# A change to a kernel

A Trainium2 kernel in raw Bass for eight cores. Each change is traced through the code before it is run; then its result is given, and at the end why.

## The inputs

From the reference program:

~~~python
D_MODEL = 1024
BATCH = 8
SEQ = 4096
DEPTH = 2
D_MIX = D_MODEL
D_A = D_MIX // 2
D_B = D_MIX - D_A
CHUNK = 128
H_A = 4
HD_A = D_A // H_A
H_B = 4
HD_B = D_B // H_B
CONV_W = 31
D_FF = 4 * D_MODEL
IN_COLS = 2 * D_A + 2 * D_B
EPS = 1e-6
def setup_inputs(seed: int = 0) -> dict:
    key = jax.random.key(seed)
    ks = jax.random.split(key, 20)
    f32 = jnp.float32
    nrm = lambda k, shape, scale: jax.random.normal(k, shape, f32) * scale
    return {
        "x": jax.random.normal(ks[0], (BATCH, SEQ, D_MODEL), f32),
        "norm1_g": 1.0 + nrm(ks[1], (DEPTH, D_MODEL), 0.05),
        "w_in": nrm(ks[2], (DEPTH, D_MODEL, IN_COLS), D_MODEL ** -0.5),
        "sgu_ln_g": 1.0 + nrm(ks[3], (DEPTH, D_A), 0.05),
        "sgu_ln_b": nrm(ks[4], (DEPTH, D_A), 0.02),
        "sgu_w": nrm(ks[5], (DEPTH, H_A, CHUNK, CHUNK), CHUNK ** -0.5),
        "sgu_b": 1.0 + nrm(ks[6], (DEPTH, H_A, CHUNK), 0.1),
        "conv_w": nrm(ks[7], (DEPTH, CONV_W, D_B), CONV_W ** -0.5),
        "conv_b": nrm(ks[8], (DEPTH, D_B), 0.02),
        "conv_ln_g": 1.0 + nrm(ks[9], (DEPTH, D_B), 0.05),
        "conv_ln_b": nrm(ks[10], (DEPTH, D_B), 0.02),
        "w_out": nrm(ks[11], (DEPTH, D_MIX, D_MODEL), D_MIX ** -0.5),
        "norm2_g": 1.0 + nrm(ks[12], (DEPTH, D_MODEL), 0.05),
        "w_ff1": nrm(ks[13], (DEPTH, D_MODEL, D_FF), D_MODEL ** -0.5),
        "w_ff2": nrm(ks[14], (DEPTH, D_FF, D_MODEL), D_FF ** -0.5),
        "final_g": 1.0 + nrm(ks[15], (D_MODEL,), 0.05),
    }
~~~

## The kernel

This version passes the check below. Parts that the changes do not touch are left out, as marked.

~~~python
import numpy as np
from contextlib import ExitStack
import concourse.bass as bass
import concourse.mybir as mybir
from concourse.bass_utils import run_bass_kernel_spmd
F32 = mybir.dt.float32
BF16 = mybir.dt.bfloat16
AF = mybir.ActivationFunctionType
ALU = mybir.AluOpType
AX = mybir.AxisListType
D = 1024
T = 4096
TB = 1024
NB = T // TB
DFF = 4096
EPS = 1e-6
NSLOT = 8
KW = 31
PH = 4
NM = TB // PH
NQ = (KW - 1 + PH - 1) // PH + 1
HALO = NQ - 1
NS = NQ * PH
O_G1, O_G2, O_GF, O_SLG, O_SLB, O_CB, O_CG, O_CBE = 0, 16, 32, 40, 48, 56, 88, 120
NPV = 152
T_WS, T_BIAS, T_TAP = 0, 1024, 2048
NPT = 2048 + 32 * NS
LI = 2
SLOTS = 8
FILLS = [("wi", 2), ("wi", 3), ("wi", 1), ("wi", 0)] + [("tap", g) for g in range(4)] + [("wo", 0), ("wo", 1)]
SEVEN = FILLS[:]
# ... lines 32 to 35 left out
KEPT_NO = {f: k for k, f in enumerate(FILLS)}
V_BANK = (0, 1, 3, 1, 0, 1, 4, 5)
MEAN_BANK = (2, 0, 3, 3)
VAR_BANK = (2, 6)
U_BANK = ((2, 3), (3, 7), (7, 6), (0, 1))
SGU_BANK = ((1, 5), (4, 2), (5, 3), (2, 5))
OUT_BANK = (4, 0, 7, 6, 2, 1, 3)
def seven(i, q):
    return i >= LI and q > 0
def fills_of(i):
    return SEVEN if i >= LI else FILLS
ALL_FILLS = [(i, f) for i in range(LI * NB) for f in fills_of(i)]
PLACE = {key: n for n, key in enumerate(ALL_FILLS)}
def slot_of(i, *fill):
    return PLACE[(i, fill)] % SLOTS
# ... lines 51 to 61 left out
def fill_before(i, *fill):
    n = PLACE[(i, fill)] - SLOTS
    return ALL_FILLS[n] if n >= 0 else None
def slot_before(i, *fill):
    prior = fill_before(i, *fill)
    return done_with(*prior) if prior else None
def following(na, nb):
    out = [[] for _ in range(na)]
    ia = ib = 0
    while ia < na or ib < nb:
        if ib >= nb or (ia < na and ia * nb <= ib * na):
            ia += 1
        else:
            out[ia - 1].append(ib)
            ib += 1
    return out
class Counts:
    def __init__(self, nc, stack, known):
        self.nc, self.stack, self.known = nc, stack, known
        self.handle, self.value, self.now = {}, {}, {}
    def sem(self, kind):
        if kind not in self.handle:
            self.handle[kind] = self.stack.enter_context(self.nc.semaphore("s_" + kind))
        return self.handle[kind]
    def tick(self, kind, *key, by=1):
        self.value[kind] = self.value.get(kind, 0) + by
        self.now[(kind,) + key] = self.value[kind]
        return self.sem(kind), by
    def dma(self, kind, *key):
        return self.tick(kind, *key, by=16)
class Waits:
    def __init__(self, engine, counts):
        self.engine, self.counts, self.seen = engine, counts, {}
    def wait_ge(self, kind, *key):
        v = self.counts.known.get((kind,) + key)
        if v is None:
            assert not self.counts.known, (kind,) + key
            return
        if self.seen.get(kind, 0) < v:
            self.engine.wait_ge(self.counts.sem(kind), v)
            self.seen[kind] = v
def build_once(known):
    nc = bass.Bass("TRN2", target_bir_lowering=False)
    xT = nc.dram_tensor("xT", [D, T], F32, kind="ExternalInput").ap()
    w_in = nc.dram_tensor("w_in", [2 * D, 2048], F32, kind="ExternalInput").ap()
    w_out = nc.dram_tensor("w_out", [2 * D, D], F32, kind="ExternalInput").ap()
    w_ff1 = nc.dram_tensor("w_ff1", [2 * D, DFF], F32, kind="ExternalInput").ap()
    w_ff2 = nc.dram_tensor("w_ff2", [2 * DFF, D], F32, kind="ExternalInput").ap()
    pv_d = nc.dram_tensor("pv", [128, NPV], F32, kind="ExternalInput").ap()
    pt_d = nc.dram_tensor("pt", [128, NPT], F32, kind="ExternalInput").ap()
    outT = nc.dram_tensor("outT", [D, T], F32, kind="ExternalOutput").ap()
    tapd = nc.dram_tensor("tapd", [8, 128, 4096], BF16, kind="Internal").ap()
    spd = nc.dram_tensor("spd", [4, PH, 128, NM], BF16, kind="Internal").ap()
    gad = nc.dram_tensor("gad", [4, PH, 128, NM], BF16, kind="Internal").ap()
    wbd = nc.dram_tensor("wbd", [LI, len(FILLS), 128, 4096], BF16, kind="Internal").ap()
    ssd = nc.dram_tensor("ssd", [LI, 4, 2, 128, 4096], BF16, kind="Internal").ap()
    st = ExitStack()
    C = Counts(nc, st, known)
    def sb(name, shape, dt):
        return st.enter_context(nc.sbuf_tensor(name, shape, dt))
    X = sb("X", [128, 8, TB], F32)
    H = sb("H", [128, 8, TB], BF16)
    MIX = sb("MIX", [128, 8, TB], BF16)
    U = sb("U", [128, 4, TB], BF16)
    VN = sb("VN", [128, 8, 512], BF16)
    Fb = sb("F", [128, 2, 8, 512], BF16)
    GP = sb("GP", [128, 4, PH, HALO + NM], BF16)
    TAIL = sb("TAIL", [128, 2, 4, PH, HALO], BF16)
    SIG = sb("SIG", [128, 2, 512], F32)
    RT = sb("RT", [128, 2, 512], F32)
    SQ = sb("SQ", [128, 2, 1024], BF16)
    CS = sb("CS", [128, 2, NM], BF16)
    NSD = sb("NSD", [128, 2, 512], F32)
    W = sb("W", [128, SLOTS, 8, 512], BF16)
    TP8 = sb("TP8", [128, 32, 128], BF16)
    NSF = sb("NSF", [128, 512], F32)
    PV = sb("PV", [128, NPV], F32)
    TAPS = sb("TAPS", [128, 32, NS], BF16)
    MASK = sb("MASK", [128, 32], BF16)
    WM = sb("WM", [128, 8, 128], BF16)
    ADD = sb("ADD", [128, 8, 128], F32)
    ONESB = sb("ONESB", [128, 128], BF16)
    SEL = sb("SEL", [128, 128], BF16)
    ONESJ = sb("ONESJ", [128, 128], BF16)
    NEGJ = sb("NEGJ", [128, 128], BF16)
    CBS = sb("CBS", [128, 8], F32)
    CBC = sb("CBC", [128, 32], F32)
    ST = sb("ST", [128, 8, 6], F32)
    MV = sb("MV", [128, 8, 2], F32)
    SDV = sb("SDV", [128, 8], F32)
    RV = sb("RV", [128, 8], F32)
    EPSC = sb("EPSC", [128, 1], F32)
    WARM = sb("WARM", [128, 1], F32)
    PSA = st.enter_context(nc.psum_tensor("ps", [128, 4096], F32))
    def bank(b, n=1):
        return PSA[:, b * 512:(b + n) * 512]
# ... lines 158 to 162 left out
    PT = F_f32[:, 0:NPT]
    NJF = F_f32[:, NPT:NPT + 128]
    def gv(tc):
        return F_f32[:, tc * 512:(tc + 1) * 512]
    def cc_buf(gi):
        return (MIX_f32[:, 0:1024], MIX_f32[:, 1024:2048], SIGf, NSDf)[gi]
    def tsl(tt):
        return slice(tt * 512, (tt + 1) * 512)
    def chunks(ap):
        return ap.rearrange("p (c j m) -> p c j m", c=4, j=PH)
    def phases(ap):
        return ap.rearrange("p j (c m) -> p c j m", c=4)
    def mixv(kc, tt):
        return MIX[:, kc, :].rearrange("p (j m) -> p j m", j=PH)[:, :, tt * 128:(tt + 1) * 128]
    def pvc(off, i):
        return PV[:, off + i: off + i + 1]
    def xs(dc, tt):
        return X[:, dc, tsl(tt)]
    def ms(dc, tt):
        return MIX_f32[:, dc * 512:(dc + 1) * 512]
    def sqbuf(name, dc):
        return X2[:, dc, :] if name == "u" else VN[:, dc, :]
    def sqfirst(name):
        flat = (U if name == "u" else VN)[:].rearrange("p a b -> p (a b)")
        return flat[:, 0:1024].bitcast(F32)
    SQ_F32 = SQ[:].rearrange("p a b -> p (a b)").bitcast(F32)
    def sqpart(name, dc):
        return sqfirst(name) if dc == 0 else SQ_F32[:, (dc % 2) * 512:(dc % 2) * 512 + 512]
    def half(slot, k):
        return W[:, slot, 4 * k:4 * k + 4, :].rearrange("p a b -> p (a b)")
    VNf = VN[:].rearrange("p a b -> p (a b)")
    GPf = GP[:].rearrange("p a b c -> p (a b c)")
    def product(name):
        return (VNf[:, 0:2048], VNf[:, 2048:4096], GPf[:, 0:2048], GPf[:, 2048:4096])[name - 1]
    Uf32 = U[:].rearrange("p a b -> p (a b)").bitcast(F32)
    def part(name, j, q=0):
        if name == "rc" and q == 3:
            return Uf32[:, (j % 2) * 512:(j % 2) * 512 + 512]
        return {"p1": SQ_F32[:, (j % 2) * 512:(j % 2) * 512 + 512], "u2": SIG[:, j % 2, :], "u3": RT[:, j % 2, :],
                "rc": NSD[:, j % 2, :]}[name]
    def f_event(i, q, tt, hc):
        return ("fa" if seven(i, q) and (tt or hc >= 4) else "f", i, q, tt, hc)
    def added(i, n, tt):
        return tt == 1 if n == "n2" else n == "nf" or i % LI > 0
    NADD = 4
    def tapflat(slot):
        return W[:, slot, :, :].rearrange("p a b -> p (a b)")
    def mean_ap(gi):
        return RT[:, gi // 2, (gi % 2) * NM:(gi % 2 + 1) * NM]
    relu_slots = [SIG[:, 0, :], SIG[:, 1, :], RT[:, 0, :], RT[:, 1, :]]
    NL = LI * NB
    def place(i):
        return i // LI, i % LI
    def is_last(i):
        return i % LI == LI - 1
    def has_more(i):
        return is_last(i) and i + 1 < NL
    def carry_of(i):
        if i == 0:
            return []
        if i % LI:
            return [("ss1", 1), ("h1", 8)]
        return [("fs", 1), ("fx", 10), ("xr", 8)]
    def expand(parts):
        return [(n, k) for n, c in parts for k in range(c)]
    def tensor_program():
        pe, on = nc.tensor, Waits(nc.tensor, C)
        emptied = {}
        turn = {"banks": [0, 1, 2, 3, 4, 5], "k": 0}
        def set_banks(banks):
            turn["banks"], turn["k"] = banks, 0
        def next_bank():
            b = turn["banks"][turn["k"] % len(turn["banks"])]
            turn["k"] += 1
            return b
        def claim(b, *by):
            if b in emptied:
                on.wait_ge(*emptied[b])
            emptied[b] = by
        def weights_in(i, *fill):
            if i == 0 and fill[0] == "wi" and fill[1] >= 2:
                return
            if fill[0] == "tap":
                if i >= LI:
                    on.wait_ge("tapld%d" % fill[1], i)
                return
            on.wait_ge("w%d" % slot_of(i, *fill), i, fill)
        def norm_sum(i, n, tt, buf):
            b = 6 + tt
            claim(b, "ln", i, n, tt)
            first = NADD if added(i, n, tt) else 0
            for dc in range(first, 8):
                if dc == first and first:
                    on.wait_ge("sqadd", i, n, tt, NADD)
                else:
                    on.wait_ge("sq", i, n, tt, dc)
                mm = pe.matmul(bank(b), lhsT=ONESB[:], rhs=sqbuf(buf, dc), start=(dc == first), stop=(dc == 7))
            mm.then_inc(*C.tick("ss", i, n, tt))
# ... lines 261 to 292 left out
        def v_mm(i, tc):
            s = slot_of(i, "wi", 1)
            weights_in(i, "wi", 1)
            b = V_BANK[tc]
            claim(b, "gv", i, tc)
            for dc in range(8):
                on.wait_ge("h", i, "n1", tc // 4, dc)
                mm = pe.matmul(bank(b), lhsT=H[:, dc, tc * 128:(tc + 1) * 128], rhs=W[:, s, dc, :],
                               start=(dc == 0), stop=(dc == 7))
            mm.then_inc(*C.tick("v", i, tc))
        def u_mm(i, cc, tt):
            s = slot_of(i, "wi", 0)
            weights_in(i, "wi", 0)
            b = U_BANK[cc][tt]
            claim(b, "ug", i, cc, tt)
            for dc in range(8):
                mm = pe.matmul(bank(b), lhsT=W[:, s, dc, cc * 128:(cc + 1) * 128], rhs=H[:, dc, tsl(tt)],
                               start=(dc == 0), stop=(dc == 7))
            mm.then_inc(*C.tick("u", i, cc, tt))
# ... lines 312 to 331 left out
        def conv_mean(i, gi):
            b = MEAN_BANK[gi]
            claim(b, "cmean", i, gi)
            on.wait_ge("csum", i, gi)
            pe.matmul(bank(b)[:, 0:NM], lhsT=NEGJ[:], rhs=CS[:, gi % 2, :], start=True,
                      stop=True).then_inc(*C.tick("mean", i, gi))
        def conv_var(i, pair):
            b = VAR_BANK[pair]
            claim(b, "cln", i, pair)
            for k in range(2):
                on.wait_ge("csq", i, 2 * pair + k)
                for a in range(PH):
                    mm = pe.matmul(bank(b)[:, k * NM:(k + 1) * NM], lhsT=ONESJ[:],
                                   rhs=SQ[:, k, a * NM:(a + 1) * NM], start=(a == 0), stop=(a == PH - 1))
            mm.then_inc(*C.tick("var", i, pair))
# ... lines 347 to 369 left out
        def wout_whole(i, tt, dco):
            b = next_bank()
            claim(b, "xo", i, tt, dco)
            wout_mm(i, tt, dco, b, range(8))
        def ff1_mm(i, q, tt, hc):
            s = slot_of(i, "w1", q, hc // 4)
            weights_in(i, "w1", q, hc // 4)
            b = next_bank()
            claim(b, "f", i, q, tt, hc)
            ff1_bank[(i, q, tt, hc)] = b
            for dc in range(8):
                on.wait_ge("h", i, "n2", tt, dc)
                mm = pe.matmul(bank(b), lhsT=W[:, s, dc, (hc % 4) * 128:(hc % 4 + 1) * 128], rhs=H[:, dc, tsl(tt)],
                               start=(dc == 0), stop=(dc == 7))
            mm.then_inc(*C.tick("ff1", i, q, tt, hc))
# ... lines 385 to 388 left out
            def of(slot, k, j):
                return [W[:, slot, 4 * k + kc, j * 128:(j + 1) * 128] for kc in range(4)]
            def tile(k, tt):
                return [H[:, 4 * k + kc, tsl(tt)] for kc in range(4)]
            def summed(name):
                return [product(name)[:, kc * 512:(kc + 1) * 512] for kc in range(4)]
            def multiply(kind, j, b, lhs, rhs, start):
                for kc in range(4):
                    mm = pe.matmul(bank(b), lhsT=lhs[kc], rhs=rhs[kc], start=start and kc == 0,
                                   stop=kc == 3, skip_group_check=True)
                mm.then_inc(*C.tick("product", kind, i, q, j))
            def p1(j):
                claim(banks[3 * (j % 2)], "f", i, q, 0, j)
                multiply("p1", j, banks[3 * (j % 2)], of(w[0], 0, j), tile(0, 0), True)
            def p6(j):
                claim(banks[3 * (j % 2) + 1], "combined", "c21", i, q, j)
                multiply("p6", j, banks[3 * (j % 2) + 1], of(w[2], 1, j), summed(2), True)
            def p5(j):
                claim(banks[3 * (j % 2) + 2], "combined", "c12", i, q, j)
                multiply("p5", j, banks[3 * (j % 2) + 2], of(w[2], 0, j), summed(1), True)
            def p2(j):
                on.wait_ge("p1c", i, q, j)
                multiply("p2", j, banks[3 * (j % 2)], of(w[0], 1, j), tile(1, 0), False)
            def p7(j):
                on.wait_ge("combined", "u2", i, q, j)
                multiply("p7", j, banks[3 * (j % 2) + 1], of(w[3], 0, j), summed(3), False)
            def p4(j):
                on.wait_ge("combined", "u3", i, q, j)
                multiply("p4", j, banks[3 * (j % 2) + 1], of(w[1], 1, j), summed(4), False)
            def p3(j):
                on.wait_ge("combined", "c22", i, q, j)
                multiply("p3", j, banks[3 * (j % 2) + 2], of(w[3], 1, j), tile(1, 1), False)
# ... lines 421 to 458 left out
        def ff2_mm(i, q, tt, dco):
            b = next_bank()
            claim(b, "xf", i, q, tt, dco)
            ff2_part(i, q, tt, dco, b, (0, 1, 2, 4, 5, 6, 3, 7) if seven(i, q) else range(8), True, True)
        on.wait_ge("sel")
        claim(0, "jones")
        pe.matmul(bank(0)[:, 0:128], lhsT=SEL[:], rhs=SEL[:], start=True, stop=True).then_inc(*C.tick("selmm"))
        on.wait_ge("ones")
        norm_sum(0, "n1", 0, "u")
        for i in range(NL):
# ... lines 469 to 476 left out
            for gi in range(4 if i else 0):
                gated(i, 0, gi)
                for k in fol[gi]:
                    if carry[k][0] == "ss1":
                        norm_sum(i, "n1", 1, "u")
                    if carry[k][0] == "fs":
                        norm_sum(i - 1, "nf", 1, "v")
            for gi in range(4):
                gated(i, 1, gi)
            if i == 0:
                on.wait_ge("cbs")
                on.wait_ge("njf")
                claim(2, "cbc")
                pe.matmul(bank(2)[:, 0:8], lhsT=NJF, rhs=CBS[:], start=True, stop=True).then_inc(*C.tick("cbm"))
                on.wait_ge("wm")
                for hf in range(2):
                    claim(6 + hf, "add")
                    pe.matmul(bank(6 + hf), lhsT=ONESB[:], rhs=WM[:, hf * 4:hf * 4 + 4, :].rearrange("p a t -> p (a t)"),
                              start=True, stop=True).then_inc(*C.tick("wsum", hf))
            if i < LI:
                on.wait_ge("jones")
# ... lines 498 to 533 left out
            for dco in range(8):
                wout_whole(i, 1, dco)
                if dco == 0:
                    norm_sum(i, "n2", 0, "v")
            for q in range(3):
                if seven(i, q):
                    seven_quarter(i, q)
                for hc in range(0 if seven(i, q) else 8):
                    ff1_mm(i, q, 0, hc)
                    if q == 0 and hc == 1:
                        norm_sum(i, "n2", 1, "u")
                for hc in range(0 if seven(i, q) else 8):
                    ff1_mm(i, q, 1, hc)
                pre = expand([("sq", 8), ("ss", 1)]) if more and q == 2 else []
                fol = following(16, len(pre))
                for k in range(16):
                    if not seven(i, q) or k >= 3:
                        ff2_mm(i, q, k // 8, k % 8)
                    for j in fol[k]:
                        if pre[j][0] == "ss":
                            norm_sum(i + 1, "n1", 0, "u")
            if seven(i, 3):
                seven_quarter(i, 3)
                for dco in range(3, 8):
                    ff2_mm(i, 3, 0, dco)
                for dco in range(8):
                    ff2_mm(i, 3, 1, dco)
                    if dco == 1:
                        if last:
                            norm_sum(i, "nf", 0, "v")
                        else:
                            norm_sum(i + 1, "n1", 0, "u")
                if more:
                    norm_sum(i + 1, "n1", 1, "u")
            else:
                for hc in range(8):
                    ff1_mm(i, 3, 0, hc)
                for dco in range(8):
                    ff2_mm(i, 3, 0, dco)
                side = side_of(i)
                fol = following(8, len(side))
                for hc in range(8):
                    ff1_mm(i, 3, 1, hc)
                    for j in fol[hc]:
                        if side[j][0] == "fs":
                            norm_sum(i, "nf", 0, "v")
                        elif side[j][0] == "ss0":
                            norm_sum(i + 1, "n1", 0, "u")
                        elif side[j][0] == "ss1":
                            norm_sum(i + 1, "n1", 1, "u")
                for dco in range(8):
                    ff2_mm(i, 3, 1, dco)
        norm_sum(NL - 1, "nf", 1, "v")
    def side_of(i):
        if not is_last(i):
            return expand([("none", 1), ("ss0", 1), ("h0", 8)])
        return expand([("none", 1), ("fs", 1), ("fx", 10)] + ([("sq1", 8), ("ss1", 1)] if has_more(i) else []))
    def scalar_program():
        act, on = nc.scalar, Waits(nc.scalar, C)
        prev = {"norm": None, "seven": None}
        def square(i, n, tt, dc, src, buf):
            if src is ms:
                on.wait_ge("xm%d" % dc, i, tt)
            elif i == 0 and n == "n1":
                on.wait_ge("x%d%d" % (tt, dc), 0)
            elif n == "n2":
                on.wait_ge("xo", i, tt, dc)
            else:
                on.wait_ge("xf", i if n == "nf" else i - 1, 3, tt, dc)
            if dc == 0:
                if i == 0 and n == "n1":
                    pass
                elif buf == "v":
                    if n == "n2":
                        on.wait_ge("sgu", i, 3, 1)
                    else:
                        on.wait_ge("ss", i, "n2" if tt == 0 else "nf", 0)
                        if seven(i, 3) and n != "n2":
                            on.wait_ge("product", "p3", i, 3, 3)
                        elif i < LI and n != "n2":
                            on.wait_ge("st0", i, 3)
                else:
                    if n == "n2":
                        on.wait_ge("sgu2", i, 3, 1)
                    else:
                        on.wait_ge("ss", *((i - 1, "n2", 1) if tt == 0 else (i, "n1", 0)))
            if added(i, n, tt) and dc <= NADD:
                if dc in (1, 2):
                    if prev["norm"]:
                        on.wait_ge("sqadd", *prev["norm"], dc + 2)
                    if prev["seven"]:
                        on.wait_ge("fa", *prev["seven"], 0, 7)
                elif dc >= 3:
                    on.wait_ge("sqadd", i, n, tt, dc - 2)
                if dc == NADD:
                    prev["norm"] = (i, n, tt)
                out = sqpart(buf, dc)
            else:
                out = sqbuf(buf, dc)
            if dc == 0 and buf == "u" and prev["seven"]:
                on.wait_ge("f", *prev["seven"], 0, 3)
            act.activation(out=out, in_=src(dc, tt), func=AF.Square).then_inc(*C.tick("sq", i, n, tt, dc))
        def rstd(i, n, tt, ns, free=None):
            on.wait_ge("eps")
            on.wait_ge("ss", i, n, tt)
            if free is not None:
                on.wait_ge(*free)
            if prev["seven"]:
                on.wait_ge("f", *prev["seven"], 0, 3)
            act.activation(out=ns, in_=bank(6 + tt), func=AF.Ln, bias=EPSC[:], scale=1.0 / D).then_inc(*C.tick("ln", i, n, tt))
            on.wait_ge("ln", i, n, tt)
            act.activation(out=ns, in_=ns, func=AF.Exp, scale=-0.5).then_inc(*C.tick("rstd", i, n, tt))
        def rstd1(i, tt):
            rstd(i, "n1", tt, NSD[:, tt, :], ("h", i - 1, "n2", tt, 7) if i else None)
        def rstdf(i, tt):
            free = ("fin", i, 0, 7) if tt else (("fin", i - LI, 1, 7) if i >= LI else None)
            rstd(i, "nf", tt, NSF[:], free)
        def warm(func):
            act.activation(out=WARM[:], in_=EPSC[:], func=func)
        def tanh(i, tt, gi):
            on.wait_ge("proj", i, tt, gi)
            if tt == 0 and gi < 2 and i > 0:
                on.wait_ge(*(("fa", i - 1, 3, 1, 3) if seven(i - 1, 3) else ("f", i - 1, 3, 1, 7)))
            elif tt or gi >= 2:
                on.wait_ge("glu", i, *((tt, gi - 2) if gi >= 2 else (0, gi + 2)))
            act.activation(out=SIG[:, gi % 2, :], in_=bank(proj_banks.get((i, tt, gi), (0, 0))[1]), func=AF.Sigmoid
                           ).then_inc(*C.tick("tanh", i, tt, gi))
        def v_gelu(i, tc):
            on.wait_ge("v", i, tc)
            if i == 0:
                on.wait_ge("add")
                on.wait_ge("wm")
                on.wait_ge("tapcast")
            elif tc == 0:
                on.wait_ge("ff2", i - 1, 3, 1, 7)
            act.activation(out=gv(tc), in_=bank(V_BANK[tc]), func=AF.Gelu).then_inc(*C.tick("gv", i, tc))
        def u_gelu(i, cc, tt):
            on.wait_ge("u", i, cc, tt)
            if cc == 0:
                on.wait_ge("ss", i, "n1", 1)
            act.activation(out=U[:, cc, tsl(tt)], in_=bank(U_BANK[cc][tt]),
                           func=AF.Gelu).then_inc(*C.tick("ug", i, cc, tt))
        def conv_mean(i, gi):
            on.wait_ge("mean", i, gi)
            if i > 0 and gi == 0:
                on.wait_ge(*(("fa", i - 1, 3, 1, 7) if seven(i - 1, 3) else ("f", i - 1, 3, 1, 7)))
            act.activation(out=mean_ap(gi), in_=bank(MEAN_BANK[gi])[:, 0:NM],
                           func=AF.Identity).then_inc(*C.tick("cmean", i, gi))
        def conv_sq(i, gi):
            on.wait_ge("evac", i, gi)
            if gi >= 2:
                on.wait_ge("var", i, 0)
            elif i > 0:
                on.wait_ge("sgu2", i - 1, 3, 1)
            act.activation(out=SQ[:, gi % 2, :], in_=cc_buf(gi), func=AF.Square).then_inc(*C.tick("csq", i, gi))
        def ln_conv(i, p):
            on.wait_ge("eps")
            on.wait_ge("var", i, p)
            on.wait_ge("evac", i, 2 * p + 1)
            act.activation(out=RT[:, p, :], in_=bank(VAR_BANK[p]), func=AF.Ln, bias=EPSC[:],
                           scale=1.0 / 128.0).then_inc(*C.tick("cln", i, p))
            on.wait_ge("cln", i, p)
            act.activation(out=RT[:, p, :], in_=RT[:, p, :], func=AF.Exp, scale=-0.5).then_inc(*C.tick("crstd", i, p))
        def ln_v(i, p):
            ts = slice(4 * p, 4 * p + 4)
            on.wait_ge("vstat", i, 4 * p + 3)
            act.activation(out=SDV[:, ts], in_=MV[:, ts, 1], func=AF.Ln, bias=EPSC[:],
                           scale=1.0).then_inc(*C.tick("vln", i, p))
            on.wait_ge("vln", i, p)
            if i > 0:
                on.wait_ge("vn", i - 1, 4 * p + 3)
            act.activation(out=RV[:, ts], in_=SDV[:, ts], func=AF.Exp, scale=-0.5).then_inc(*C.tick("vrstd", i, p))
# ... lines 706 to 715 left out
        def relu(i, q, tt, hc):
            k = (q * 16 + tt * 8 + hc)
            on.wait_ge("ff1", i, q, tt, hc)
            if k >= 4:
                p = k - 4
                on.wait_ge("f", i, p // 16, (p // 8) % 2, p % 8)
            elif k < 2:
                on.wait_ge("silu", i, 2)
            else:
                on.wait_ge("cnorm", i, 3)
            act.activation(out=relu_slots[k % 4], in_=bank(ff1_bank.get((i, q, tt, hc), 0)),
                           func=AF.Relu).then_inc(*C.tick("relu", i, q, tt, hc))
        def relu_square(i, q, name, j, tt, hc):
            v = part(name, j)
            act.activation(out=v, in_=v, func=AF.Relu).then_inc(*C.tick("relua", i, q, tt, hc))
            on.wait_ge("relua", i, q, tt, hc)
            on.wait_ge("ff2", i, q - 1, tt, 7)
            act.activation(out=Fb[:, tt, hc, :], in_=v, func=AF.Square).then_inc(*C.tick("fa", i, q, tt, hc))
        def seven_relu(i, q):
            for j in range(5):
                if j < 4:
                    on.wait_ge("product", "p1", i, q, j)
                    if j >= 2:
                        on.wait_ge("fa", i, q, 0, 4 + j - 2)
                    else:
                        on.wait_ge("sqadd", *prev["norm"], NADD)
                        if q >= 2:
                            on.wait_ge("fa", i, q - 1, 0, 4 + j + 2)
                    act.activation(out=part("p1", j), in_=bank(seven_bank.get((i, q), [0] * 6)[3 * (j % 2)]),
                                   func=AF.Identity).then_inc(*C.tick("p1c", i, q, j))
                if j:
                    on.wait_ge("combined", "c22", i, q, j - 1)
                    relu_square(i, q, "u3", j - 1, 1, 4 + j - 1)
                    on.wait_ge("combined", "c21", i, q, j - 1)
                    relu_square(i, q, "p1", j - 1, 0, 4 + j - 1)
                if j < 4:
                    on.wait_ge("product", "p2", i, q, j)
                    if j >= 2:
                        on.wait_ge("f", i, q, 0, j - 2)
                    elif q == 2:
                        on.wait_ge("f", i, 1, 0, j + 2)
                    elif q == 3:
                        on.wait_ge("ss", i, "n2", 1)
                        if has_more(i):
                            on.wait_ge("ss", i + 1, "n1", 0)
                    else:
                        on.wait_ge("h", i, "n2", 1, 7)
                    act.activation(out=part("rc", j, q), in_=bank(seven_bank.get((i, q), [0] * 6)[3 * (j % 2)]),
                                   func=AF.Relu).then_inc(*C.tick("relu", i, q, 0, j))
                if j:
                    on.wait_ge("combined", "c12", i, q, j - 1)
                    relu_square(i, q, "u2", j - 1, 1, j - 1)
            prev["seven"] = (i, q)
        def n2_rstd(i, tt):
            rstd(i, "n2", tt, NSD[:, tt, :], ("silu", i, 3))
# ... lines 771 to 773 left out
        for i in range(NL):
            more, last = has_more(i), is_last(i)
            carry = expand(carry_of(i))
            fol = following(4, len(carry))
            for gi in range(4):
                tanh(i, 0, gi)
                if i == 0 and gi == 3:
                    for dc in range(8):
                        square(0, "n1", 1, dc, xs, "v")
                    rstd1(0, 1)
                for k in fol[gi]:
                    what, dc = carry[k]
                    if what == "ss1":
                        rstd1(i, 1)
                    elif what == "fs":
                        rstdf(i - 1, 1)
# ... lines 790 to 824 left out
            for cc in range(4):
                u_gelu(i, cc, 1)
            for dco in range(8):
                square(i, "n2", 0, dco, xs, "v")
            for dco in range(8):
                square(i, "n2", 1, dco, xs, "u")
                if dco == 0:
                    n2_rstd(i, 0)
            for q in range(3):
                if seven(i, q):
                    seven_relu(i, q)
                for hc in range(0 if seven(i, q) else 8):
                    relu(i, q, 0, hc)
                    if q == 0 and hc == 1:
                        n2_rstd(i, 1)
                for hc in range(0 if seven(i, q) else 8):
                    relu(i, q, 1, hc)
                if more and q == 2:
                    for dc in range(8):
                        square(i + 1, "n1", 0, dc, ms, "u")
                    rstd(i + 1, "n1", 0, NSD[:, 0, :], ("h", i, "n2", 0, 7))
            if seven(i, 3):
                seven_relu(i, 3)
                for dco in range(8):
                    if last:
                        square(i, "nf", 0, dco, xs, "v")
                    else:
                        square(i + 1, "n1", 0, dco, xs, "u")
                if last:
                    rstdf(i, 0)
                else:
                    rstd1(i + 1, 0)
                for dco in range(8):
                    if more:
                        square(i + 1, "n1", 1, dco, ms, "u")
                    if last:
                        square(i, "nf", 1, dco, xs, "v")
                    else:
                        square(i + 1, "n1", 1, dco, xs, "u")
                if more:
                    rstd1(i + 1, 1)
            else:
                for hc in range(8):
                    relu(i, 3, 0, hc)
                for dco in range(8):
                    if last:
                        square(i, "nf", 0, dco, xs, "v")
                    else:
                        square(i + 1, "n1", 0, dco, xs, "u")
                side = side_of(i)
                fol = following(8, len(side))
                for hc in range(8):
                    relu(i, 3, 1, hc)
                    for j in fol[hc]:
                        what, dc = side[j]
                        if what == "fs":
                            rstdf(i, 0)
                        elif what == "sq1":
                            square(i + 1, "n1", 1, dc, ms, "u")
                        elif what == "ss0":
                            rstd1(i + 1, 0)
                        elif what == "ss1":
                            rstd1(i + 1, 1)
                for dco in range(8):
                    if last:
                        square(i, "nf", 1, dco, xs, "v")
                    else:
                        square(i + 1, "n1", 1, dco, xs, "u")
        rstdf(NL - 1, 1)
    def vector_program():
        dve, on = nc.vector, Waits(nc.vector, C)
        def norm_h(i, n, tt, dc, src):
            l = i % LI
            on.wait_ge("pv", 0)
            on.wait_ge("rstd", i, n, tt)
            if n == "n2":
                on.wait_ge("u", i, 3, tt)
            elif i > 0:
                on.wait_ge(*(("product", "p3", i - 1, 3, 3) if seven(i - 1, 3) else ("ff1", i - 1, 3, tt, 7)))
            if src is ms:
                on.wait_ge("xm%d" % dc, i, tt)
            ho, ns, xa = H[:, dc, tsl(tt)], NSD[:, tt, :], src(dc, tt)
            dve.scalar_tensor_tensor(out=ho, in0=xa, scalar=pvc(O_G1 if n == "n1" else O_G2, l * 8 + dc), in1=ns,
                                     op0=ALU.mult, op1=ALU.mult).then_inc(*C.tick("h", i, n, tt, dc))
        def sq_add(i, n, tt, k, buf):
            if not added(i, n, tt):
                return
            on.wait_ge("sq", i, n, tt, k)
            if k > 1:
                on.wait_ge("sqadd", i, n, tt, k - 1)
            out = sqbuf(buf, NADD) if k == NADD else sqfirst(buf)
            dve.tensor_tensor(out=out, in0=sqfirst(buf), in1=sqpart(buf, k),
                              op=ALU.add).then_inc(*C.tick("sqadd", i, n, tt, k))
        def final_x(i, tt, dc):
            on.wait_ge("rstd", i, "nf", tt)
            on.wait_ge("sq", i, "nf", tt, dc)
            on.wait_ge("xf", i, 3, tt, dc)
            dve.scalar_tensor_tensor(out=xs(dc, tt), in0=xs(dc, tt), scalar=pvc(O_GF, dc), in1=NSF[:], op0=ALU.mult,
                                     op1=ALU.mult).then_inc(*C.tick("fin", i, tt, dc))
        def final_step(i, tt, k):
            if k % 5 < 4:
                final_x(i, tt, (k // 5) * 4 + k % 5)
        def gate(i, tt, gi):
            on.wait_ge("tanh", i, tt, gi)
            if i and not is_last(i):
                on.wait_ge("h", i, "n1", 1, 7)
                on.wait_ge("h", i, "n1", 1, 3)
            if i and is_last(i):
                on.wait_ge("wout", i - 1, 1, 7)
            dve.tensor_tensor(out=phases(mixv(4 + gi, tt)), in0=chunks(SIG[:, gi % 2, :]),
                              in1=chunks(bank(proj_banks.get((i, tt, gi), (0, 0))[0])), op=ALU.mult).then_inc(*C.tick("glu", i, tt, gi))
# ... lines 936 to 1011 left out
        def conv_norm(i, gi):
            on.wait_ge("crstd", i, gi // 2)
            on.wait_ge("csq", i, gi)
            c3 = cc_buf(gi).rearrange("p (a m) -> p a m", a=PH)
            rs = mean_ap(gi).unsqueeze(1).to_broadcast([128, PH, NM])
            dve.tensor_tensor(out=c3, in0=c3, in1=rs, op=ALU.mult).then_inc(*C.tick("cnorm", i, gi))
        def v_stat(i, tc):
            on.wait_ge("gv", i, tc)
            if i > 0:
                on.wait_ge("vln", i - 1, tc // 4)
            dve.bn_stats(out=ST[:, tc, :], in_=gv(tc)).then_inc(*C.tick("vst", i, tc))
            on.wait_ge("vst", i, tc)
            dve.bn_aggr(out=MV[:, tc, :], in_=ST[:, tc, :]).then_inc(*C.tick("vstat", i, tc))
        def v_norm(i, tc):
# ... lines 1026 to 1032 left out
            elif is_last(i - 1):
                on.wait_ge("ss", i - 1, "nf", 1)
            else:
                on.wait_ge("ss", i - 1, "n2", 0)
            dve.tensor_scalar(out=VN[:, tc, :], in0=gv(tc), scalar1=MV[:, tc, 0:1], scalar2=RV[:, tc:tc + 1],
                              op0=ALU.subtract, op1=ALU.mult).then_inc(*C.tick("vn", i, tc))
# ... lines 1039 to 1058 left out
        def wout_add(i, tt, dco):
            on.wait_ge("wout", i, tt, dco)
            if i % LI == 0:
                on.wait_ge("x%d%d" % (tt, dco), i)
            else:
                on.wait_ge("sq", i, "n1", tt, dco)
            dve.tensor_tensor(out=chunks(xs(dco, tt)), in1=chunks(xs(dco, tt)),
                              in0=bank(wout_bank.get((i, tt, dco), 0)).rearrange("p (j c m) -> p c j m", j=PH, c=4),
                              op=ALU.add).then_inc(*C.tick("xo", i, tt, dco))
        def ff1_mul(i, q, tt, hc):
            on.wait_ge("relu", i, q, tt, hc)
            if q:
                on.wait_ge("ff2", i, q - 1, tt, 7)
            else:
                on.wait_ge("vn", i, 7)
            dve.tensor_tensor(out=Fb[:, tt, hc, :], in0=bank(ff1_bank.get((i, q, tt, hc), 0)),
                              in1=relu_slots[(q * 16 + tt * 8 + hc) % 4], op=ALU.mult).then_inc(*C.tick("f", i, q, tt, hc))
        def weight_sum(i, q, k):
# ... lines 1077 to 1079 left out
            if k == 1:
                on.wait_ge("ss", i, "n2", 0)
                if q >= 2:
                    on.wait_ge("st0", i, q - 1)
# ... lines 1084 to 1093 left out
        def tile_sum(i, k):
            if k == 1:
                on.wait_ge("h", i, "n2", 1, 7)
                on.wait_ge("ss", i, "n2", 0)
            else:
                on.wait_ge("tsum", i, k - 1)
# ... lines 1100 to 1102 left out
            def quarter(k, tt):
                return H[:, 4 * k:4 * k + 4, tsl(tt)]
            def v(name):
                return product(name).rearrange("p (a b) -> p a b", a=4)
# ... lines 1107 to 1109 left out
        def seven_add(kind, i, q, j, b, add, out):
            dve.tensor_tensor(out=out, in0=bank(seven_bank.get((i, q), [0] * 6)[3 * (j % 2) + b]), in1=add,
                              op=ALU.add).then_inc(*C.tick("combined", kind, i, q, j))
        def seven_sums(i, q):
            for j in range(5):
                if j:
                    on.wait_ge("product", "p7", i, q, j - 1)
                    if j >= 3:
                        on.wait_ge("fa", i, q, 1, 4 + j - 3)
                    elif q >= 2:
                        on.wait_ge("fa", i, q - 1, 1, 4 + j + 1)
                    else:
                        on.wait_ge("f", i, 0, 1, 7)
                    seven_add("u3", i, q, j - 1, 1, part("p1", j - 1), part("u3", j - 1))
                    on.wait_ge("combined", "u3", i, q, j - 1)
                    on.wait_ge("product", "p5", i, q, j - 1)
                    seven_add("c22", i, q, j - 1, 2, part("u3", j - 1), part("u3", j - 1))
                if j < 4:
                    on.wait_ge("product", "p6", i, q, j)
                    on.wait_ge("p1c", i, q, j)
                    if j >= 2:
                        on.wait_ge("fa", i, q, 1, j - 2)
                    elif q >= 2:
                        on.wait_ge("fa", i, q - 1, 1, j + 2)
                    else:
                        on.wait_ge("f", i, 0, 1, 7)
                    seven_add("u2", i, q, j, 1, part("p1", j), part("u2", j))
                if j:
                    on.wait_ge("product", "p4", i, q, j - 1)
                    seven_add("c21", i, q, j - 1, 1, part("p1", j - 1), part("p1", j - 1))
                if j < 4:
                    on.wait_ge("relu", i, q, 0, j)
                    on.wait_ge("ff2", i, q - 1, 0, 7)
                    dve.tensor_tensor(out=Fb[:, 0, j, :], in0=bank(seven_bank.get((i, q), [0] * 6)[3 * (j % 2)]),
                                      in1=part("rc", j, q), op=ALU.mult).then_inc(*C.tick("f", i, q, 0, j))
                if j:
                    on.wait_ge("product", "p3", i, q, j - 1)
                    on.wait_ge("combined", "u2", i, q, j - 1)
                    seven_add("c12", i, q, j - 1, 2, part("u2", j - 1), part("u2", j - 1))
        def ff2_add(i, q, tt, dco):
            on.wait_ge("ff2", i, q, tt, dco)
            if q == 0:
                on.wait_ge("sq", i, "n2", tt, dco)
                on.wait_ge("h", i, "n2", tt, dco)
            else:
                on.wait_ge("xf", i, q - 1, tt, dco)
            dve.tensor_tensor(out=xs(dco, tt), in0=bank(ff2_bank.get((i, q, tt, dco), 0)), in1=xs(dco, tt),
                              op=ALU.add).then_inc(*C.tick("xf", i, q, tt, dco))
# ... lines 1158 to 1167 left out
        for i in range(NL):
# ... lines 1169 to 1242 left out
            for dco in range(8):
                wout_add(i, 0, dco)
                if 2 <= dco <= NADD + 1:
                    sq_add(i, "n2", 0, dco - 1, "v")
            for dco in range(8):
                wout_add(i, 1, dco)
                if 2 <= dco <= NADD + 1:
                    sq_add(i, "n2", 1, dco - 1, "u")
                if 2 <= dco <= 5:
                    norm_h(i, "n2", 0, 2 * dco - 4, xs)
                    norm_h(i, "n2", 0, 2 * dco - 3, xs)
            for q in range(3):
                fol = following(8, 9)
                if seven(i, q):
                    seven_sums(i, q)
                for hc in range(0 if seven(i, q) else 8):
                    ff1_mul(i, q, 0, hc)
                    if q == 0:
                        for k in fol[hc]:
                            if k:
                                norm_h(i, "n2", 1, k - 1, xs)
                for hc in range(0 if seven(i, q) else 8):
                    ff1_mul(i, q, 1, hc)
                    if q in (1, 2) and hc % 2:
                        weight_sum(i, q, hc // 2 + 1)
                for k in range(16):
                    if q == 0 and seven(i, 1) and k in (2, 5, 8, 11):
                        tile_sum(i, k // 3 + 1)
                    ff2_add(i, q, k // 8, k % 8)
                    if more and q == 2 and 2 <= k <= 2 * NADD and k % 2 == 0:
                        sq_add(i + 1, "n1", 0, k // 2, "u")
            if seven(i, 3):
                seven_sums(i, 3)
                for dco in range(8):
                    ff2_add(i, 3, 0, dco)
                    if more:
                        norm_h(i + 1, "n1", 0, dco, ms)
                    if 2 <= dco <= NADD + 1:
                        if last:
                            sq_add(i, "nf", 0, dco - 1, "v")
                        else:
                            sq_add(i + 1, "n1", 0, dco - 1, "u")
                for dco in range(8):
                    ff2_add(i, 3, 1, dco)
                    if dco >= 4:
                        for k in (2 * dco - 8, 2 * dco - 7):
                            if last:
                                final_x(i, 0, k)
                            else:
                                norm_h(i + 1, "n1", 0, k, xs)
                    if 3 <= dco <= NADD + 2:
                        if last:
                            sq_add(i, "nf", 1, dco - 2, "v")
                        else:
                            sq_add(i + 1, "n1", 1, dco - 2, "u")
                if more:
                    for dco in (4, 5, 6, 7, 0, 1, 2, 3):
                        norm_h(i + 1, "n1", 1, dco, ms)
            else:
                for hc in range(8):
                    ff1_mul(i, 3, 0, hc)
                    if nb == 0 and hc >= 4:
                        weight_sum(i, 3, hc - 3)
                for dco in range(8):
                    ff2_add(i, 3, 0, dco)
                    if more:
                        norm_h(i + 1, "n1", 0, dco, ms)
                    if 2 <= dco <= NADD + 1:
                        if last:
                            sq_add(i, "nf", 0, dco - 1, "v")
                        else:
                            sq_add(i + 1, "n1", 0, dco - 1, "u")
                side = side_of(i)
                fol = following(8, len(side))
                for hc in range(8):
                    ff1_mul(i, 3, 1, hc)
                    for j in fol[hc]:
                        what, k = side[j]
                        if what == "fx":
                            final_step(i, 0, k)
                        elif what == "h0":
                            norm_h(i + 1, "n1", 0, k, xs)
                        elif what == "sq1" and 1 <= k <= NADD:
                            sq_add(i + 1, "n1", 1, k, "u")
                for dco in range(8):
                    ff2_add(i, 3, 1, dco)
                    if more:
                        norm_h(i + 1, "n1", 1, dco, ms)
                    if 2 <= dco <= NADD + 1:
                        if last:
                            sq_add(i, "nf", 1, dco - 1, "v")
                        else:
                            sq_add(i + 1, "n1", 1, dco - 1, "u")
        for k in range(10):
            final_step(NL - 1, 1, k)
# ... lines 1338 to 1345 left out
        def masks():
            gp.memset(MASK[:], 1.0).then_inc(*C.tick("mz", 0))
            on.wait_ge("mz", 0)
            gp.affine_select(out=MASK[:], in_=MASK[:], pattern=[[-PH, 32]], compare_op=ALU.is_ge, fill=0.0, base=0,
                             channel_multiplier=1).then_inc(*C.tick("mz", 1))
            on.wait_ge("mz", 1)
            gp.affine_select(out=MASK[:], in_=MASK[:], pattern=[[PH, 32]], compare_op=ALU.is_ge, fill=0.0, base=PH - 1,
                             channel_multiplier=-1).then_inc(*C.tick("mask"))
            gp.memset(TAIL[:], 0.0).then_inc(*C.tick("tailzero"))
# ... lines 1355 to 1411 left out
    def sync_program():
        sp, on = nc.sync, Waits(nc.sync, C)
        def x_load(i, tt, dc):
            nb = i // LI
            if i > 0:
                on.wait_ge("out%d%d" % (tt, dc // 4), i - 1)
            t0 = nb * TB + tt * 512
            sp.dma_start(out=xs(dc, tt), in_=xT[dc * 128:(dc + 1) * 128, t0:t0 + 512]).then_inc(*C.dma("x%d%d" % (tt, dc), i))
        def x_ahead(i, tt, dc):
            nb = i // LI
            t0 = nb * TB + tt * 512
            if tt == 0:
                on.wait_ge("wout", i - 1, 1, 7)
            else:
                on.wait_ge("h", i, "n1", 0, dc)
            sp.dma_start(out=ms(dc, tt), in_=xT[dc * 128:(dc + 1) * 128, t0:t0 + 512]).then_inc(*C.dma("xm%d" % dc, i, tt))
        def spread_out(i, gi):
            on.wait_ge("glu", i, 1, gi)
            sp.dma_start(out=spd[gi].rearrange("a (c j) m -> (a c) (j m)", j=PH),
                         in_=MIX[:, 4 + gi, :]).then_inc(*C.dma("sout%d" % gi, i))
# ... lines 1432 to 1442 left out
        def gather_out(i, gi):
            on.wait_ge("silu", i, gi)
            sp.dma_start(out=gad[gi].rearrange("a p m -> p a m"),
                         in_=GP[:, gi, :, HALO:HALO + NM]).then_inc(*C.dma("gout%d" % gi, i))
        def gather_in(i, gi):
            on.wait_ge("gout%d" % gi, i)
            sp.dma_start(out=MIX[:, 4 + gi, :],
                         in_=gad[gi].rearrange("a (c j) m -> (a c) (j m)", j=PH)).then_inc(*C.dma("gather%d" % gi, i))
        def keep(i, *fill):
            s = slot_of(i, *fill)
            if i == 0 and fill[0] == "wi" and fill[1] >= 2:
                for kc in range(8):
                    on.wait_ge("wk%d" % kc, 0)
            else:
                on.wait_ge("w%d" % s, i, fill)
            sp.dma_start(out=wbd[i, KEPT_NO[fill]], in_=tapflat(s)).then_inc(*C.dma("ws%d" % s, i, fill))
        def keep_sums(i, q):
            on.wait_ge("sums", i, q, 2)
            sp.dma_start(out=ssd[i, q, 0], in_=VNf[:, 0:4096]).then_inc(*C.dma("st0", i, q))
            on.wait_ge("sums", i, q, 4)
            sp.dma_start(out=ssd[i, q, 1], in_=GPf[:, 0:4096]).then_inc(*C.dma("st1", i, q))
        def out_store(i, tt, hf):
            nb = i // LI
            c0 = nb * TB + tt * 512
            on.wait_ge("fin", i, tt, hf * 4 + 3)
            dst = outT.rearrange("(dc p) t -> p dc t", p=128)[:, hf * 4:hf * 4 + 4, c0:c0 + 512]
            sp.dma_start(out=dst, in_=X[:, hf * 4:hf * 4 + 4, tsl(tt)]).then_inc(*C.dma("out%d%d" % (tt, hf), i))
# ... lines 1470 to 1538 left out
        for tt in range(2):
# ... lines 1540 to 1550 left out
def build_program():
    _, counts = build_once({})
    nc, _ = build_once(counts)
    return nc
# ... lines 1555 to 1562 left out
    def phase(a):
        return np.repeat(f(a).reshape(32, 32).T, PH, axis=0)
# ... lines 1565 to 1584 left out
_CACHE = {}
def kernel(**inputs):
    x = np.asarray(inputs["x"], dtype=np.float32)
    B = x.shape[0]
# ... lines 1589 to 1604 left out
~~~

## The check

Each version is built for the chip and then run in the instruction-level simulator with its race detector on. The run must end, and the outputs must be finite and agree with the reference within bounds. A version can fail by a data race, a semaphore race, a deadlock, NaN or inf, wrong values, a read of memory that it has not written, or a refusal by the build. The simulator fills memory that was never written with NaN and refuses most reads of bytes that still belong to an earlier tile.

## Change 1, to the kernel above

~~~diff
--- before.py
+++ after.py
@@ -203,7 +203,9 @@
     def f_event(i, q, tt, hc):
         return ("fa" if seven(i, q) and (tt or hc >= 4) else "f", i, q, tt, hc)
     def added(i, n, tt):
-        return tt == 1 if n == "n2" else n == "nf" or i % LI > 0
+        if n == "n1":
+            return i % LI > 0 and not (tt == 1 and seven(i - 1, 3))
+        return tt == 1 if n == "n2" else True
     NADD = 4
     def tapflat(slot):
         return W[:, slot, :, :].rearrange("p a b -> p (a b)")
@@ -556,6 +558,8 @@
                 seven_quarter(i, 3)
                 for dco in range(3, 8):
                     ff2_mm(i, 3, 0, dco)
+                    if more and dco == 5:
+                        norm_sum(i + 1, "n1", 1, "u")
                 for dco in range(8):
                     ff2_mm(i, 3, 1, dco)
                     if dco == 1:
@@ -563,8 +567,6 @@
                             norm_sum(i, "nf", 0, "v")
                         else:
                             norm_sum(i + 1, "n1", 0, "u")
-                if more:
-                    norm_sum(i + 1, "n1", 1, "u")
             else:
                 for hc in range(8):
                     ff1_mm(i, 3, 0, hc)
@@ -846,23 +848,24 @@
             if seven(i, 3):
                 seven_relu(i, 3)
                 for dco in range(8):
+                    if more and dco < 4:
+                        square(i + 1, "n1", 1, 2 * dco, ms, "u")
+                        square(i + 1, "n1", 1, 2 * dco + 1, ms, "u")
                     if last:
                         square(i, "nf", 0, dco, xs, "v")
                     else:
                         square(i + 1, "n1", 0, dco, xs, "u")
+                    if more and dco == 6:
+                        rstd1(i + 1, 1)
                 if last:
                     rstdf(i, 0)
                 else:
                     rstd1(i + 1, 0)
                 for dco in range(8):
-                    if more:
-                        square(i + 1, "n1", 1, dco, ms, "u")
                     if last:
                         square(i, "nf", 1, dco, xs, "v")
                     else:
                         square(i + 1, "n1", 1, dco, xs, "u")
-                if more:
-                    rstd1(i + 1, 1)
             else:
                 for hc in range(8):
                     relu(i, 3, 0, hc)
@@ -1284,7 +1287,9 @@
                             sq_add(i + 1, "n1", 0, dco - 1, "u")
                 for dco in range(8):
                     ff2_add(i, 3, 1, dco)
-                    if dco >= 4:
+                    if more:
+                        norm_h(i + 1, "n1", 1, (dco + 4) % 8, ms)
+                    elif dco >= 4:
                         for k in (2 * dco - 8, 2 * dco - 7):
                             if last:
                                 final_x(i, 0, k)
@@ -1296,8 +1301,8 @@
                         else:
                             sq_add(i + 1, "n1", 1, dco - 2, "u")
                 if more:
-                    for dco in (4, 5, 6, 7, 0, 1, 2, 3):
-                        norm_h(i + 1, "n1", 1, dco, ms)
+                    for k in range(8):
+                        final_x(i, 0, k)
             else:
                 for hc in range(8):
                     ff1_mul(i, 3, 0, hc)
~~~

### Trace

1. The hunks, in the diff's order.
 - `added`: the n1 norm of an odd block whose predecessor satisfies `seven(i - 1, 3)` loses its partial adds at tt 1. Touches U, SQ and the counts `sq` and `sqadd`.
 - tensor_program, seven branch: `norm_sum(i + 1, "n1", 1, "u")` moves from the end to just after `ff2_mm(i, 3, 0, 5)`. Touches bank 7 and `ss`.
 - scalar_program: the eight `square(i + 1, "n1", 1, ...)` move into the first dco loop, two per trip for dco 0 to 3, ahead of the nf square. `rstd1(i + 1, 1)` goes after dco 6. Touches `xm*`, U and NSD[:, 1].
 - vector_program, second loop: `norm_h(i + 1, "n1", 1, (dco + 4) % 8, ms)` replaces the late `final_x` in blocks with more. Touches H, MIX and X.
 - vector_program, end: `final_x(i, 0, k)` for eight k replaces the tail of norm_h. Touches X, NSF and `fin`.

2. Which blocks are affected. LI = 2, NB = 4, NL = 8. `seven(i, 3)` holds for i >= 2. `has_more` needs i odd and i + 1 < 8, so i is 1, 3 or 5. The moved code under `more` runs at i = 3 and 5. `added(i, "n1", 1)` turns false at i = 3, 5, 7. Even blocks had no n1 adds before and have none now. The nf result stays True.

3. Block 2 to block 3, the first place where `added` differs. Does the ACT write of X2[:, 1..4] for (3, n1, 1) hit live bytes of U?
 - dc 0 waits `on.wait_ge("ss", ... (i, "n1", 0))`, that is ss(3, n1, 0), so PE has read the previous squares. That sum itself waited for sqadd NADD, so the adds over `sqfirst` are done too.
 - The rc parts of quarter 3 lie in Uf32. `if dc == 0 and buf == "u" and prev["seven"]` waits f(2, 3, 0, 3), the DVE multiply that reads the last of them.
 - `norm_sum(3, "n1", 1, "u")` takes first = 0 and waits for all eight `sq`. `sq_add` returns at once for this norm. Both ends agree.
 - `u_gelu` at cc == 0 waits ss(i, n1, 1) before it overwrites U.
 These close on those lines. The sqbuf view X2 is declared in a left-out line; its eight 512-wide rows match U's 4 x 1024.

4. `prev["norm"]` is now set less often. After block 2 it stays at (3, n1, 0) until the n2 norm of block 3, tt 1. The keys looked up, sqadd(3, n1, 0, 3), (.., 4), exist, since that norm is still added. `seven_relu` uses (i, n2, 1), which is added. No missing key follows.

5. Block 3, ACT order after `seven_relu(3, 3)`, written out for the first trips:
 - dco 0: square(4, n1, 1, 0), square(4, n1, 1, 1), square(3, nf, 0, 0).
 - dco 1: square(4, n1, 1, 2), square(4, n1, 1, 3), square(3, nf, 0, 1).
 - dco 2: square(4, n1, 1, 4), (.., 5), square(3, nf, 0, 2).
 - dco 3: square(4, n1, 1, 6), (.., 7), square(3, nf, 0, 3).
 Each n1 square has src `ms`, so it begins with `on.wait_ge("xm%d" % dc, i, tt)`, here xm of dc for (4, 1).

6. Who raises xm(4, 1)? `x_ahead(4, 1, dc)` on SP. Since tt is 1, it runs `on.wait_ge("h", i, "n1", 0, dc)`, that is h(4, n1, 0, dc). The wait is needed: `ms(dc, tt)` ignores tt, so both halves share MIX_f32[:, dc*512:(dc+1)*512], and the tt 0 data must be consumed by norm_h first. The calling loop in sync_program is left out, but the wait is inside the printed function that ticks "xm".

7. Who raises h(4, n1, 0, dc)? In vector_program's first seven loop: `ff2_add(i, 3, 0, dco)`, then `if more: norm_h(i + 1, "n1", 0, dco, ms)`, then `if 2 <= dco <= NADD + 1:` `sq_add(i, "nf", 0, dco - 1, "v")`. With NADD = 4 the DVE order is:
 - dco 0: ff2_add 0, norm_h 0.
 - dco 1: ff2_add 1, norm_h 1.
 - dco 2: ff2_add 2, norm_h 2, sq_add(3, nf, 0, 1).
 - dco 3: ff2_add 3, norm_h 3, sq_add(3, nf, 0, 2).

8. Do these two orders fit together? sq_add(3, nf, 0, 1) is not skipped, as added(3, nf, 0) is True. It waits `on.wait_ge("sq", i, n, tt, k)`, that is sq(3, nf, 0, 1).
 - On ACT that square stands behind square(4, n1, 1, 3).
 - square(4, n1, 1, 3) waits xm3 for (4, 1).
 - That load waits h(4, n1, 0, 3).
 - norm_h(4, n1, 0, 3) is in DVE trip 3, behind sq_add(3, nf, 0, 1) in trip 2.
 The chain closes on itself: DVE waits for ACT, ACT for SP, SP for DVE.

9. Can any wait be met early? Test of the counts:
 - `h` is raised only by norm_h on the DVE, and the value for (4, n1, 0, 3) is the running count at that very instruction. At the stop the count is one short, since norm_h 2 was the last to run. The norm_h calls of the tt 1 half come later still.
 - `xm3` for (4, 1) is 16 above the value for (4, 0). The loads of tt 0 alone do not reach it.
 - `sq` for (3, nf, 0, 1) is two ticks after square(4, n1, 1, 3) minus one, and in any case is counted after it. ACT has done squares 0, 1, nf 0 and 2 only.
 - `seen` in Waits could drop a wait only where an equal or larger value was already awaited on that kind by the same engine. ACT awaits xm3 (4, 1) nowhere earlier, and no larger value was possible.
 A correction to the third line: the needed `sq` is simply the tick after the stuck square, so two ticks are missing.
 The queues are in order: the Trainium skill's PSUM page says that ScalarE and VectorE queues are strict FIFO, so neither engine passes its blocked instruction.

10. Why the old order ran: all eight nf squares of tt 0 were ahead of the n1 tt 1 squares on ACT, so DVE trips 0 to 7 finished and every h(4, n1, 0, dc) rose. The shift to two n1 squares per trip makes ACT need norm_h 2*dco + 1 before the nf square dco, while DVE offers only norm_h up to dco + 1 before it needs that square. At dco 0 the demand is 1 and the offer is sufficient; at dco 1 the demand is 3 and the offer is 2.

11. norm_sum in bank 7 waits for the bank's recorded user and would need sq(4, n1, 1, 7), which is never reached. `rstd1(4, 1)` waits h(3, n2, 1, 7) before writing NSD[:, 1], which is long done. The late `final_x(i, 0, k)` keeps its rstd, sq and xf waits, and `rstdf(i, 1)` still waits fin(i, 0, 7). None of these comes before the stop, and no race was found in block 2.

12. Weighing. The cycle in step 8 depends on no timing: it arises at block 3 on every schedule, from printed lines alone. Blocks 0 to 2 show no earlier fault in the changed code. The forecast is that ACT, DVE and SP stop for ever in block 3's last quarter.

Verdict before the run: it deadlocks (chance of passing: 3 in 100).

### Result

The version deadlocked.

~~~text
DeadlockException: Deadlock detected!
simulate(): machine quiescent with 5 timeline(s) still parked — deadlock:
  Core 0: ACT waits for SP, SP waits for DVE, DVE waits for ACT.
  Core 0: ACT is stuck at I-17444 (EventSemaphore, just before kernel.py:637): s_xm3 (Sem207) is 48 and must be >= 64. SP I-25802 (DMACopy, kernel.py:1432) would add 16, but comes 1 instruction after I-25801, where SP is stuck; 2 more instructions would add to it.
  Core 0: SP is stuck at I-25801 (EventSemaphore, just before kernel.py:1432): s_h (Sem107) is 131 and must be >= 132. DVE I-22097 (TensorScalarPtr, kernel.py:910) would add 1, but comes 6 instructions after I-22091, where DVE is stuck; 124 more instructions would add to it.
  Core 0: DVE is stuck at I-22091 (EventSemaphore, just before kernel.py:919): s_sq (Sem103) is 156 and must be >= 158. ACT I-17445 (Activation, kernel.py:637) would add 1, but comes 1 instruction after I-17444, where ACT is stuck; 163 more instructions would add to it.
  Core 0: PL is stuck at I-25222 (EventSemaphore, just before kernel.py:1411): s_proj (Sem115) is 32 and must be >= 40. PE I-7913 (Matmult, kernel.py:276) would add 1, but comes 135 instructions after I-7778, where PE is stuck; 31 more instructions would add to it.
  Core 0: PE is stuck at I-7778 (EventSemaphore, just before kernel.py:261): s_sq (Sem103) is 156 and must be >= 157. ACT I-17445 (Activation, kernel.py:637) would add 1, but comes 1 instruction after I-17444, where ACT is stuck; 163 more instructions would add to it.
~~~

## Trying a fix

Step 8 found this cycle: ACT lacks xm3 64, SP lacks h 132, DVE lacks sq 158. PE's early norm_sum hides another: square 7 needs norm_h 7, behind ff2_add 7, behind PE's later ff2_mm 7. Issuing norm_h in pairs supplies both; delaying squares alone would not.

~~~diff
--- before.py
+++ after.py
@@ -1279,6 +1279,7 @@
                 for dco in range(8):
                     ff2_add(i, 3, 0, dco)
-                    if more:
-                        norm_h(i + 1, "n1", 0, dco, ms)
+                    if more and dco < 4:
+                        norm_h(i + 1, "n1", 0, 2 * dco, ms)
+                        norm_h(i + 1, "n1", 0, 2 * dco + 1, ms)
                     if 2 <= dco <= NADD + 1:
                         if last:
~~~

DVE trip 2 now offers norm_h 0 to 5 before sq_add 1, while ACT asks for 3. All eight are issued by trip 3, so norm_sum after ff2_mm 5 can finish. Their rstd and p3 waits are already satisfiable and the h keys keep their order. The risk lies in the later final_x: a left-out SP order may put something needed behind out_store. Bank 7 reuse is another, smaller risk. Chance of passing: 82 in 100.

The patched version passed the check.

The pass confirms that the printed cycle is gone and that PE's early `norm_sum` now completes; it was not run on a chip. No run stopped at the second cycle, which rests on reading. The patch cures the fault and keeps the whole change, giving up only the alternation of one `norm_h` with each `ff2_add` in that loop. SP's order stands in left-out lines; the passing run shows only that nothing needed was held for ever behind `out_store`, as the forecast had feared.

## Why change 1 failed

The rule comes from the code's waits and queue order: a square moved ahead in one queue must not need a load whose release stands, in another queue, behind a wait for something after that square. Before the change, all eight nf squares of tt 0 preceded these n1 squares on ACT, and PE summed them last. A chip would hang too: the waits are the kernel's own, and the Trainium skill calls the ScalarE and VectorE queues strict FIFO.

The trace in hindsight. The forecast was right. Step 8 decided it, resting on the orders in steps 5 and 7, and the message names the same three engines and wait kinds. Step 9's counts and step 10's demand of 3 against an offer of 2 hold.

One remark is false: step 11 says that none of its places comes before the stop. PE had by then entered the moved `norm_sum(i + 1, "n1", 1, "u")`: the square at which it is parked is the fourth of that norm's. Step 11 also saw that this sum needs sq(4, n1, 1, 7), but did not follow that square back to `ff2_mm(i, 3, 0, 7)`, which PE issues later.

Step 3 relied on X2, whose declaration is left out. Step 6 left SP's calling loop unseen, and the message confirms that SP was waiting there. PE and PL were outside the cycle that the message names. The failing run did not reach step 11's other orderings; the patched version ran through them and passed.

To carry over. When squares that wait on a reloaded buffer are moved earlier in one in-order queue, follow each load's release wait to the engine that raises it, and check trip by trip that this engine does not first wait for something queued behind the moved squares, or behind a sum that needs them.
